# A change to a kernel

A Trainium2 kernel in Tile. Each change is traced through the code before it is run; then its result is given, and at the end why.

## The inputs

From the reference program:

~~~python
D_MODEL = 2048
BATCH = 1
SEQ = 512
DEPTH = 1
HEAD_DIM = 128
N_HEADS = D_MODEL // HEAD_DIM
N_HEADS_A = N_HEADS // 2
N_HEADS_B = N_HEADS - N_HEADS_A
WIDTH_A = N_HEADS_A * HEAD_DIM
WIDTH_B = N_HEADS_B * HEAD_DIM
DIL_CONFIGS = ((128, 1), (512, 4), (2048, 16))
DIL_BLOCK = 128
NSA_KV_GROUPS = 2
NSA_HPG = N_HEADS_B // NSA_KV_GROUPS
KV_WIDTH_B = NSA_KV_GROUPS * HEAD_DIM
CMP_BLOCK = 32
CMP_STRIDE = 16
CMP_HIDDEN = 2 * HEAD_DIM
SEL_BLOCK = 64
SEL_TOP_N = 16
SEL_FORCED_LOCAL = 2
SEL_Q_CHUNK = 64
FORCE_BONUS = 1.0e3
WIN_SIZE = 512
WIN_BLOCK = 128
N_GATES = 3
FFN_HIDDEN = -(-(8 * D_MODEL) // (3 * 256)) * 256
RMS_EPS = 1e-6
NEG_INF = -1e30
COL_SIZES = (WIDTH_A, WIDTH_A, WIDTH_A,
             WIDTH_B,
             KV_WIDTH_B, KV_WIDTH_B,
             KV_WIDTH_B, KV_WIDTH_B,
             KV_WIDTH_B, KV_WIDTH_B,
             N_HEADS_B * N_GATES)
P_IN = sum(COL_SIZES)
kernel_name = "hybrid_dilated_nsa_swiglu_block"
def setup_inputs(seed: int = 0) -> dict:
    key = jax.random.key(seed)
    ks = jax.random.split(key, 20)
    f32 = jnp.float32
    nrm = lambda k, shape, fan_in: jax.random.normal(k, shape, f32) * (fan_in ** -0.5)
    gain = lambda k, shape: 1.0 + 0.02 * jax.random.normal(k, shape, f32)
    return {
        "x": jax.random.normal(ks[0], (BATCH, SEQ, D_MODEL), f32),
        "norm1_g": gain(ks[1], (DEPTH, D_MODEL)),
        "w_in": nrm(ks[2], (DEPTH, D_MODEL, P_IN), D_MODEL),
        "cmp_pe_k": 0.1 * jax.random.normal(ks[3], (DEPTH, CMP_BLOCK, HEAD_DIM), f32),
        "cmp_w1_k": nrm(ks[4], (DEPTH, CMP_BLOCK * HEAD_DIM, CMP_HIDDEN), CMP_BLOCK * HEAD_DIM),
        "cmp_w2_k": nrm(ks[5], (DEPTH, CMP_HIDDEN, HEAD_DIM), CMP_HIDDEN),
        "cmp_pe_v": 0.1 * jax.random.normal(ks[6], (DEPTH, CMP_BLOCK, HEAD_DIM), f32),
        "cmp_w1_v": nrm(ks[7], (DEPTH, CMP_BLOCK * HEAD_DIM, CMP_HIDDEN), CMP_BLOCK * HEAD_DIM),
        "cmp_w2_v": nrm(ks[8], (DEPTH, CMP_HIDDEN, HEAD_DIM), CMP_HIDDEN),
        "grp_norm_a": gain(ks[9], (DEPTH, WIDTH_A)),
        "grp_norm_b": gain(ks[10], (DEPTH, WIDTH_B)),
        "w_out": nrm(ks[11], (DEPTH, WIDTH_A + WIDTH_B, D_MODEL), WIDTH_A + WIDTH_B),
        "norm2_g": gain(ks[12], (DEPTH, D_MODEL)),
        "w_gate": nrm(ks[13], (DEPTH, D_MODEL, FFN_HIDDEN), D_MODEL),
        "w_up": nrm(ks[14], (DEPTH, D_MODEL, FFN_HIDDEN), D_MODEL),
        "w_down": nrm(ks[15], (DEPTH, FFN_HIDDEN, D_MODEL), FFN_HIDDEN),
        "final_g": gain(ks[16], (D_MODEL,)),
    }
def setup_inputs(seed=0):
    import zlib
    import numpy as np
    out = dict(_drawn_inputs(seed))
    spreads = {}
    factors = {'norm1_g': 2.71,
     'cmp_pe_k': 8.0,
     'grp_norm_a': 15.389,
     'grp_norm_b': 15.802,
     'norm2_g': 5.2,
     'final_g': 8.433,
     'cmp_pe_v': 3.109}
    for name, (base, spread) in spreads.items():
        noise = np.random.default_rng([zlib.crc32(name.encode()), seed]).standard_normal(out[name].shape)
        drawn = base * np.exp(spread * noise) if base else spread * noise
        out[name] = __import__('jax').numpy.asarray(drawn.astype(out[name].dtype))
    for name, factor in factors.items():
        out[name] = (out[name] * factor).astype(out[name].dtype)
    return out
~~~

## The kernel

This version passes the check below. Parts that the changes do not touch are left out, as marked.

~~~python
import math
from collections import deque
from contextlib import ExitStack
import numpy as np
import concourse.bass as bass
import concourse.tile as tile
from concourse import mybir
from concourse._compat import with_exitstack
F32 = mybir.dt.float32
F32R = mybir.dt.float32r
AF = mybir.ActivationFunctionType
OP = mybir.AluOpType
S = 512
D = 2048
KB = D // 128
HD = 128
NH = 8
FF = 5632
FB = FF // 128
# ... lines 20 to 22 left out
FC = 2 * PAIRS
OWN = tuple(range(3, FB - 1, 2))
MID = tuple(range(8, 14))
END = tuple(n for n in range(KB) if n not in MID)
PASS2 = tuple(8 * b + a for a in range(8) for b in range(2))
EPS = 1e-6
# ... lines 29 to 42 stand in the diff
PAIR = 18
def plan():
    p = [("c", u) for u in range(8)]
    n = 0
    for name in ("ks", "kw", "vs", "vw"):
        for half in range(2):
            p.append(("in", name, 0, half))
            for _ in range(W1_AFTER[name][half]):
                p.append(("w1", n))
                n += 1
    for j in range(NH):
        if j == 4:
            p += [("pair", a, b, 1) for a, b in (("ks", "kw"), ("vs", "vw"))]
        p += [("pair", a, b, j) for a, b in (("qb", "qa"), ("ka", "va"))]
    for half in (1, 0):
        p += [("out", nb, half) for nb in (range(KB) if half else PASS2)]
    p += [("quad", f, q) for f in range(FB) for q in range(4)]
    p += [("dq", c, m, q) for c in range(NCH) for m in range(4) for q in range(4)]
    return p
IN_OFF = {"ks": OFF_KS, "kw": OFF_KW, "vs": OFF_VS, "vw": OFF_VW, "qb": OFF_QB, "qa": OFF_QA,
          "ka": OFF_KA, "va": OFF_VA}
@with_exitstack
def block_kernel(ctx: ExitStack, tc: tile.TileContext, xt, wst, wpr, wdn, smalls, wg, w2c, bias, ident_in, out):
# ... lines 66 to 68 left out
    pe, act, dve, pool_e, sp = nc.tensor, nc.scalar, nc.vector, nc.gpsimd, nc.sync
    base = ctx.enter_context(tc.tile_pool(name="base", bufs=1))
    wp = ctx.enter_context(tc.tile_pool(name="wp", bufs=1))
    ps = ctx.enter_context(tc.tile_pool(name="ps", bufs=1, space=bass.MemoryType.PSUM))
# ... lines 73 to 75 left out
    sm = base.tile([128, NSM], F32, name="sm")
    ident = base.tile([128, 128], F32, name="ident")
    ones = base.tile([128, 128], F32, name="ones")
    slot = {x: base.tile([128, KB * S + 64], F32R, name="a" + x) for x in "hl"}
    ah = slot["h"][:, MH:MH + KB * S].rearrange("p (a b) -> p a b", b=S)
    al = slot["l"][:, ML:ML + KB * S].rearrange("p (a b) -> p a b", b=S)
    dve.memset(ones, 1.0)
    act.activation(ident[:, :1], ones[:, :1], AF.Copy)
    warm = ps.tile([128, 512], F32, tag="misc", name="warm")
    for _ in range(12):
        pe.matmul(warm[:, :128], ones, ones, start=True, stop=True)
    raws = {}
    state = {"load": 0, "split": 0, "small": True}
    adding = {}
    done_heads = set()
    ob = scp.tile([128, KB * S], F32, name="ob")
# ... lines 92 to 94 left out
    n_units = next(u for u, d in enumerate(units) if d[0] == "quad")
    pairs = [u for u, d in enumerate(units) if d[0] == "pair"]
    small_keys = set((u, k) for u in pairs for k in ("Y", "A11", "A12", "X", "A22"))
    n_pairs = len(pairs)
    first_out = units.index(("out", 0, 1))
    loads = [(u, wst[u], None) for u in range(pairs[0])]
    for i, u in enumerate(pairs):
        a11, a12, ca, a21, a22, cb = (wpr[i, :, 128 * a:128 * b] for a, b in (
# ... lines 103 to 114 stand in the diff
    def fin(nb):
        return ("fin", nb // 2), wdn[nb:nb + 2].rearrange("n p c -> p n c"), None
    for u in range(n_units, len(units), 4):
        a11, a21, a22, a12 = (wst[u - n_pairs + q] for q in range(4))
        own = (u - n_units) // 4 in OWN
        four = {"A11": (a11, None), "Y": (a21, a22), "A12": (a12, None), "X": (a21, None if own else a11),
                "A22": (a22, None)}
        names = ("A11", "Y", "A12", "X", "A22") if own or u == n_units else ("Y", "A11", "X", "A12", "A22")
        loads += [((u, k), *four[k]) for k in names]
        if u == n_units + 4 * (FB - 1):
            loads += [fin(nb) for nb in MID[::2]]
    loads += [fin(nb) for nb in END[::2]]
    pools = {"raw": wp}
    def load_to(n):
        while state["load"] < min(n, len(loads)):
            key, src, more = loads[state["load"]]
            kind = key[0] if isinstance(key, tuple) else None
            if kind == "ob" and not done_heads >= set(range(key[1], min(key[1] + 2, (15, 7)[key[1] < 8]))):
# ... lines 133 to 176 left out
    def wsplit(n, even):
# ... lines 178 to 180 left out
        at = MH if even else WH
        return ring[n][:, at:at + 1024], ring[n][:, at + 1024:at + 2048]
    class Job:
        def __init__(self, src, n=None, part=None, prep=None, load=None, dst=None, even=False, done=(), width=1024):
            self.src, self.n, self.part, self.prep, self.load, self.dst = src, n, part, prep, load, dst
            self.even, self.done, self.width = even, done, width
        def first(self):
# ... lines 188 to 197 left out
        def second(self):
# ... lines 199 to 208 left out
        j.n, j.part = i // 2, i % 2
# ... lines 210 to 221 left out
    def mm3(o, wh, wl, mh, ml, start, stop):
        pe.matmul(o, wh, mh, start=start, stop=False)
        pe.matmul(o, wh, ml, start=False, stop=False)
        pe.matmul(o, wl, mh, start=False, stop=stop)
    def at(i, f):
        turns.setdefault(i, []).append(f)
    class Both(Job):
        def first(self):
# ... lines 230 to 233 left out
        def second(self):
# ... lines 235 to 243 left out
    class Part(Job):
        def first(self):
            self.h, self.l = (x[:, :128 * SK] for x in wsplit(self.n, self.even))
            act.activation(self.h, self.src(), AF.Copy)
    def raw_of(u, k):
        def f():
            added((u, k))
            return raws[u, k][:, :128 * SK]
        return f
    def plus(u, k):
        def f():
            y = raws[u, "Y"][:, :128 * SK]
            pool_e.tensor_tensor(y, y, raws[u, k][:, :128 * SK], op=OP.add)
            release((u, k))
        return f
    pair_at = {}
    rn = n_plain // 2
    now_at = n_plain
    for u in pairs:
        pair_at[u] = now_at
        js = {"P5": Part(raw_of(u, "Y")), "P1": Part(raw_of(u, "A11")), "P2": Part(raw_of(u, "A12")),
              "P6": Part(raw_of(u, "Y")), "C": Both(lambda u=u: raws[u, "C"], done=((u, "C"),)),
              "P7": Part(raw_of(u, "X"), done=((u, "X"),)), "P3": Part(raw_of(u, "Y"), done=((u, "Y"),)),
# ... lines 267 to 278 stand in the diff
    outs = [Job(half_of(u, k), even=True, done=(u,) if k else ()) for u in range(first_out, n_units) for k in range(2)]
    outs[1], outs[2] = outs[2], outs[1]
# ... lines 281 to 288 stand in the diff
    pos = {"half": 0}
    side_hook = [lambda: None]
    def tick():
        i = pos["half"]
        pos["half"] += 1
        if i < n_plain:
            split_to(i + (AHEAD[i] if i < len(AHEAD) else 3))
        for f in soon.pop(i, []) + turns.pop(i, []):
            f()
        load_to(i // 2 + LA if i < n_plain - 12 else len(loads))
        while lag and lag[0][0] <= i:
            lag.popleft()[1]()
        return i
    def next_half():
        i = tick()
        j = jobs[i] if i < n_plain else wide[i]
        return j.h, j.l
    def later(n, f):
        i = len(lag)
        while i and lag[i - 1][0] > pos["half"] + n:
            i -= 1
        lag.insert(i, (pos["half"] + n, f))
    def flush():
        while lag:
            lag.popleft()[1]()
    def run_unit(subs):
        for k in range(0, len(subs), 4):
            h, l = next_half()
            for s in range(4):
                o, mh, ml, st, sp_ = subs[k + s]
                mm3(o, h[:, 128 * s:128 * s + 128], l[:, 128 * s:128 * s + 128], mh, ml, st, sp_)
# ... lines 320 to 328 stand in the diff
            rs = base.tile([128, 8, 8], F32, tag="rs", name="rs", bufs=2)
            self.rs = rs
            self.v, self.y, self.z = v, y, z = rs[:, 0, :nt], rs[:, 1, :nt], rs[:, 2, :nt]
            if eps is None:
                dve.tensor_scalar(v, p[:, :32 * nt:32], 1.0 / width, EPS, op0=OP.mult, op1=OP.add)
            else:
                dve.scalar_tensor_tensor(v, p[:, :32 * nt:32], 1.0 / width, eps, op0=OP.mult, op1=OP.add)
            act.activation(y, v, AF.Sqrt)
            dve.reciprocal(y, y)
            dve.scalar_tensor_tensor(z, y, -0.5, v, op0=OP.mult, op1=OP.mult)
            dve.tensor_tensor(z, z, y, op=OP.mult)
            dve.scalar_tensor_tensor(y, z, 1.5, y, op0=OP.add, op1=OP.mult)
        def invert(self):
            dve.tensor_tensor(self.z, self.v, self.y, op=OP.mult)
            dve.tensor_scalar(self.v, self.v, EPS, None, op0=OP.mult)
    class Spread:
        def __init__(self, col, on_act=False):
            self.n = col.shape[-1]
            self.r = base.tile([128, 512], F32, tag="r", name="r", bufs=2)
            for t in range(self.n):
                r = self.r[:, 128 * t:128 * t + 128]
                if on_act:
                    act.activation(r, ident, AF.Copy, scale=col[:, t:t + 1])
                else:
                    dve.tensor_scalar(r, ident, col[:, t:t + 1], None, op0=OP.mult)
        def __call__(self, copy=True, tag="misc", bufs=1):
            pb = ps.tile([128, 512], F32, tag=tag, name="prb", bufs=bufs)
            for t in range(self.n):
                c = slice(128 * t, 128 * t + 128)
                pe.matmul(pb[:, c], ones, self.r[:, c], start=True, stop=True)
            if not copy:
                return pb
            act.activation(self.r[:, :128 * self.n], pb[:, :128 * self.n], AF.Copy)
            return self.r
    def tokens(*accs):
        return [[a[:, 128 * t:128 * t + 128] for a in accs] for t in range(accs[0].shape[-1] // 128)]
    def split_act(i, src, gain):
        act.activation(ah[:, i, :], src, AF.Copy, scale=gain)
        dve.scalar_tensor_tensor(al[:, i, :], src, gain, ah[:, i, :].bitcast(F32), op0=OP.mult,
                                 op1=OP.subtract)
    attn = ExitStack()
    ap_ = attn.enter_context(tc.tile_pool(name="attn", bufs=1))
    gates = ap_.tile([128, 4, 32], F32, name="gates")[:, :, :24]
    kc = ap_.tile([128, 64], F32, name="kc")
    acc = ap_.tile([128, 2, S], F32, name="acc")
# ... lines 374 to 381 stand in the diff
    hidt = [hidt[:, :128].rearrange("p (a r b) -> p a r b", a=2, r=1),
            hidt[:, 128:].rearrange("p (a g r b) -> p a g r b", a=2, g=2, r=3)]
    tn = {}
    for x, at_ in (("h", MH), ("l", ML)):
        t = placed(ap_, 3 * SK * 256, at_, name="t" + x).rearrange("p (n k c) -> p n k c", n=3, k=SK)
        for n, name in enumerate(("T2", "T3", "T4")):
            tn[name + x] = t[:, n]
    def tmp(name="tmp"):
        return ap_.tile([128, S], F32, tag="tmp", name=name, bufs=3)
    act.dma_start(sm, smalls)
    xc = {}
    def load_x(k):
        t = tmp("xc")
        sp.dma_start(t, xt[k])
# ... lines 396 to 399 left out
    pc = [ps.tile([128, 512], F32, tag=t, name="pc", bufs=2) for t in ("proj", "proj", "sc", "sc")]
    def square(k, x):
        t = acc[:, 0, :] if k == 0 else cp.tile([128, S], F32, tag="ku", name="xsq", bufs=2)
# ... lines 403 to 429 left out
    def kv_low():
        if pend:
            l, u, h = pend.pop()
            dve.tensor_tensor(l, u, h.bitcast(F32), op=OP.subtract)
    def kv_part(s, g, v):
        if not v:
            kv_src[0] = tmp()
# ... lines 437 to 441 left out
        u = cp.tile([128, S], F32, tag="ku", name="ku", bufs=2)
        uv = u.rearrange("p (i c) -> p i c", i=16)
        n = 32 - v
        if v:
            pool_e.memset(uv[:, :, 31:], 0.0)
        dve.tensor_tensor(uv[:, :, :n], tv[:, :, v:], sm[:, c:c + 16, None].to_broadcast([128, 16, n]), op=OP.add)
        h, l = (kvs[:, s, v, :, i, g, :] for i in range(2))
        act.activation(h, uv, AF.Copy)
        kv_low()
        pend.append((l, uv, h))
    more = deque()
    xs = {}
    t1 = {}
# ... lines 455 to 492 stand in the diff
        elif more and (len(more) > 4 or ready["t1"]):
            more.popleft()()
    kv_src = [None]
    for s in range(2):
        for g in range(2):
# ... lines 498 to 501 left out
    side_hook[0] = side
    gated = []
    def gates_in():
        gated.append(tmp())
        dve.tensor_tensor(gated[0][:48, :], pg[:48, :], r1[:48, :], op=OP.mult)
    tasks.insert(2, gates_in)
    def gates_out():
        t = gated[0]
        p = ps.tile([128, 4, 128], F32, tag="misc", name="pgt")
        for b in range(4):
            pe.transpose(p[:, b, :48], t[:48, 128 * b:128 * b + 128], ident[:48, :48])
        act.activation(gates, p[:, :, :24], AF.Copy)
# ... lines 514 to 534 left out
        pt = ps.tile([128, 512], F32, tag="misc", name="phidt")
# ... lines 536 to 549 left out
        p2 = ps.tile([128, 512], F32, tag="misc", name="pcmp")
# ... lines 551 to 564 left out
    comp = [compressed(0), compressed(1)]
# ... lines 566 to 584 left out
    hk = [0]
    dq = []
# ... lines 587 to 591 left out
    class V:
        def __init__(self, x=None):
            self.x, self.when = x, 0
        def ready(self):
            return self.x is not None and hk[0] >= self.when
        def __call__(self):
            return self.x
    def v_turn(t, tag, v, wait):
# ... lines 600 to 606 left out
        def low():
            dve.tensor_tensor(v.x[1], p, v.x[0].bitcast(F32), op=OP.subtract)
        wait(1, high)
        wait(2, low)
    SCALE = -1.0 / math.sqrt(HD)
    def load_bias(i):
        b = late["pool"].tile([128, 640], F32, tag="bias", name="bias", bufs=2)
        sp.dma_start(b, bias[i])
        return b
    class Att:
        def __init__(self, kind, uses, q, k, v, bias_t, gate, o, first, last, done=None):
            self.kind, self.uses, self.q, self.k, self.v, self.bias = kind, uses, q, k, v, bias_t
            self.gate, self.o, self.first, self.last, self.done = gate, o, first, last, done
            self.e = {}
            self.tiles = [None] if kind == "cmp" else [[3], [2], [1, 0]]
            self.s_at, self.t_at = [], []
            self.over = False
            self.when = hk[0] + 2
        def s_done(self):
            return len(self.s_at) == len(self.tiles)
        def t_done(self):
            return len(self.t_at) == len(self.tiles)
# ... lines 629 to 640 stand in the diff
            return True
        def try_s(self):
            if hk[0] < self.when:
                return False
            n = len(self.s_at)
            self.cmp_s() if self.kind == "cmp" else self.s(self.tiles[n])
            self.s_at.append(hk[0])
# ... lines 648 to 656 left out
        def s(self, tiles):
            p = ps.tile([128, 512], F32, tag="sc", name="psc", bufs=2)
# ... lines 659 to 686 left out
        def t(self, tiles):
# ... lines 688 to 694 left out
            parts = []
# ... lines 696 to 717 left out
            p = ps.tile([128, 512], F32, tag="sc", name="psc", bufs=2)
# ... lines 719 to 741 left out
        def cmp_t(self):
# ... lines 743 to 745 left out
            src = p.rearrange("p (b q) -> p b q", q=128)
            defer(1, lambda: act.activation(et_h[:96, 0:4, :], src[:96], AF.Copy))
            defer(2, lambda: dve.tensor_tensor(et_h[64:96, 0:4, :], src[64:96], et_h[64:96, 0:4, :].bitcast(F32),
                                               op=OP.subtract))
        def cmp_pv(self):
            self.o["p"] = ps.tile([128, 512], F32, tag="o", name="po")
# ... lines 752 to 754 left out
    busy = {"o": 0}
    gone_dil = [0]
    def step():
        if aux and aux[0][0]():
            aux.popleft()[1]()
            return
        if atts and atts[0].try_t():
            if atts[0].over:
                gone_dil[0] += atts.popleft().kind == "dil"
            return
        for i in range(min(3, len(atts))):
            a = atts[i]
            if not a.s_done():
                n = len(a.s_at)
# ... lines 769 to 778 stand in the diff
            if cond():
                return
            hook()
        raise RuntimeError("stuck")
    def idle():
        return gone_dil[0] == NH and not atts and not aux and not dq
    first_acc = {0: True, 1: True}
    def head_done(i, grp):
        def f(p):
            last = i % 8 == 7
            busy["o"] = hk[0] + 7
            if last:
                def put():
                    if "pairs" not in rest:
                        defer(1, put)
                    else:
                        split_act(7 if grp else 15, p, sm[:, (SM_GA, SM_GB)[grp] + 7:(SM_GA, SM_GB)[grp] + 8])
                        rest["split", grp] = True
                defer(1, put)
            else:
                out = []
                def copy():
                    out.append(base.tile([128, S], F32, tag="r", name="ost", bufs=2))
                    act.activation(out[0], p, AF.Copy)
                    act.dma_start(ob[:, S * i:S * i + S], out[0])
                    done_heads.add(i)
                defer(2, copy)
            def square():
                a = acc[:, grp, :]
                if first_acc[grp]:
                    act.activation(a, p, AF.Square)
                    first_acc[grp] = False
                    return
                t = out[0] if not last else base.tile([128, S], F32, tag="r", name="ost", bufs=2)
                act.activation(t, p, AF.Square)
                defer(1, lambda: pool_e.tensor_tensor(a, a, t, op=OP.add))
            defer(2 if last else 5, square)
        return f
    def proj_block(upto=None):
        return ps.tile([128, 512], F32, tag="proj", name="pp", bufs=2)
    live = {}
# ... lines 820 to 827 stand in the diff
        pe.matmul(o, wh, ml, start=False, stop=False, skip_group_check=True)
        pe.matmul(o, wl, mh, start=False, stop=stop, skip_group_check=True)
    xterm = {"P1": tuple(a[:, 0:SK, LO] for a in (ah, al)), "P2": tuple(a[:, SK:2 * SK, LO] for a in (ah, al)),
             "P3": tuple(a[:, SK:2 * SK, HI] for a in (ah, al)), "P5": tuple(a[:, 0:SK, HI] for a in (ah, al))}
    for name, t in (("P4", "T4"), ("P6", "T2"), ("P7", "T3")):
        xterm[name] = tuple(tn[t + x] for x in "hl")
    def pair(u, names, finish_a, finish_b):
# ... lines 835 to 838 left out
        def bank(key, tag):
            b[key] = ps.tile([128, 512], F32, tag=tag, name=key, bufs=1 if tag == "misc" else 2)
        def copy(key, o, p):
            def f():
                if key not in tl:
                    room()
                    tl[key] = tmp("t" + key)
                    live[u, key] = True
                act.activation(tl[key][:, o], p, AF.Copy)
# ... lines 848 to 886 left out
        dve.scalar_tensor_tensor(t, t, scale, r1, op0=OP.mult, op1=OP.mult)
# ... lines 888 to 891 left out
    def finish(tag, scale, free_, then, keep=False):
        def f(t, gone):
            scaled(t, scale)
            def high():
                need(free_)
                x = two(tag, MH if tag[0] == "k" else WH)
                act.activation(x[0], t, AF.Copy)
                def low():
                    dve.tensor_tensor(x[1], t, x[0].bitcast(F32), op=OP.subtract)
                    if not keep:
                        gone()
                    then(x + ((t, gone) if keep else ()))
                later(1, low)
            later(1, high)
        return f
    def finish_v(tag, scale, free_, v):
        def f(t, gone):
            scaled(t, scale)
            start = hk[0] + 1
            def run():
                v_turn(t, tag, v, defer)
                gone()
            aux.append((lambda: hk[0] > start and free_(), run))
# ... lines 915 to 962 left out
    side_hook[0] = hook
    rest = {}
# ... lines 965 to 974 left out
    def run_pair(u):
        _, a, b, j = units[u]
# ... lines 977 to 996 left out
        else:
            v = V()
            def got(k):
                need(s_free("dil"))
                atts.append(Att("dil", "dil", rest["qa"], k, v, bias_of(ba, j), None, {}, True, True, head_done(j, 0)))
# ... lines 1002 to 1005 left out
    for n, u in enumerate(pairs):
        if n == n_pairs - 1:
            t0 = pair_at[u]
            for i in range(6):
                def back(i=i):
                    k = 8 + i - i % 2
                    split_act(i, raws["ob", k][:, S * (i % 2):S * (i % 2) + S], sm[:, SM_GB + i:SM_GB + i + 1])
                    if i % 2:
                        release(("ob", k))
                at(t0 + 11 + i, back)
            def back6():
                split_act(6, raws["ob", 14][:, :S], sm[:, SM_GB + 6:SM_GB + 7])
                release(("ob", 14))
            at(n_out + 1, back6)
            for i in range(7):
                def back2(i=i):
                    k = i - i % 2
# ... lines 1023 to 1029 stand in the diff
    ORDER = ("P1", "P5", "P6", "P2", "P7", "P3", "P4")
    def quad_jobs(u, order, even, own):
        def raw(k):
            return lambda: raws[u, k]
        def comb(k, to="Y", last=True):
            def f():
                dve.tensor_tensor(raws[u, to], raws[u, to], raws[u, k], op=OP.add)
                if last:
                    release((u, k))
            return f
        r = {"P1": Job(raw("A11"), even=even), "P5": Job(raw("Y")), "P6": Job(raw("Y"), prep=comb("A11", last=not own)),
             "P2": Job(raw("A12")), "P7": Job(raw("X"), prep=comb("A11", "X") if own else None, done=((u, "X"),)),
             "P3": Job(raw("Y"), prep=comb("A12"), done=((u, "Y"),)), "P4": Job(raw("A22"), done=((u, "A22"),))}
        return [r[p] for p in order]
    def kept(i):
        def f():
            t, n = ("B11", "T1", "B21", "T4", "")[i // 2], i % 2
            return tuple(slot[t + x][:, WH + 512 * n:WH + 512 * n + 512] for x in "hl")
        return f
    sched = [("g", f, 0) for f in range(FB)] + [("mid", 0, 0)] + [("d", c, m) for c in range(NCH) for m in range(4)]
    now_at = n_wide
    for i, (kind, f, m) in enumerate(sched):
        i -= kind == "d"
        if kind == "mid":
            todo = [Job(lambda nb=nb: raws["fin", nb // 2], done=(("fin", nb // 2),)) for nb in MID[::2]]
        else:
            todo = quad_jobs(n_units + 4 * i, ORDER if i else ORDER0, i in (1, 2, FB, FB + 2) or i % 4 == 1, i in OWN)
        for job in todo:
            job.n = rn
            rn += 1
            wide[now_at] = job
            at(now_at - 4, job.first)
            at(now_at - 3, job.second)
            if job.prep:
                at(now_at - 5, job.prep)
            now_at += 2
    for i in turns:
        if i % 2 and i > n_wide - 6:
            turns[i].sort(key=lambda f: f.__name__ != "second")
    for i, nb in enumerate(END):
        job = wide[now_at] = Job(lambda nb=nb: raws["fin", nb // 2][:, 512 * (nb % 2):512 * (nb % 2) + 512],
                                 dst=kept(i), done=(("fin", nb // 2),) if nb % 2 else ())
        at(now_at - 4, job.first)
# ... lines 1073 to 1096 stand in the diff
            ffn = rest["ffn"] = ctx.enter_context(tc.tile_pool(name="ffn", bufs=1))
            for name in ("B11", "T1", "B21", "T4"):
                for x in "hl":
                    slot[name + x] = ffn.tile([128, 2048 + 64], F32R, name=name + x)
                term[name] = tuple(slot[name + x][:, at:at + 2048].rearrange("p (a b) -> p a b", b=256)
                                   for x, at in (("h", MH), ("l", ML)))
            rest["hs"] = ffn.tile([128, KB, S], F32, name="hs")
            pools["rawx"] = ffn
            free["rawx"] = 2
            for nb in range(KB):
# ... lines 1107 to 1113 stand in the diff
        if idle():
            close_attention()
    def add_b(nb, p):
        h = rest["hs"][:, nb, :]
        dve.tensor_tensor(h, h, rest["a"], op=OP.mult)
        dve.tensor_tensor(p, p, rest["q"], op=OP.mult)
        dve.tensor_tensor(h, h, p, op=OP.add)
# ... lines 1121 to 1140 stand in the diff
            pab.append((nb, p))
    rab, hs, ffn = rest["r"], rest["hs"], rest["ffn"]
    for i, name in enumerate(("T3", "T2", "B22")):
        term[name] = tuple(a[:, 4 * i:4 * i + 4, :].rearrange("p a (b c) -> p (a b) c", c=256) for a in (ah, al))
    def ft(name="ft"):
        return ffn.tile([128, S], F32, tag="ft", name=name, bufs=2)
    sacc = ft("sacc")
    def gain2(nb):
        return sm[:, SM_G2 + nb:SM_G2 + nb + 1]
    def high(name, n, src, gain=1.0):
        act.activation(term[name][0][:, n, :], src, AF.Copy, scale=gain)
    def low(name, n, src, gain=None):
        h, l = (a[:, n, :] for a in term[name])
        if gain is None:
            dve.tensor_tensor(l, src, h.bitcast(F32), op=OP.subtract)
        else:
            dve.scalar_tensor_tensor(l, src, gain, h.bitcast(F32), op0=OP.mult, op1=OP.subtract)
    def terms(nb):
        h, k, n = hs[:, nb, :], hs[:, nb % 8, :], nb % 8
        g, gk = gain2(nb), gain2(nb % 8)
        sq = ps.tile([128, S], F32, tag="sc", name="sq", bufs=2)
        t = ps.tile([128, S], F32, tag="t", name="tm", bufs=2)
# ... lines 1163 to 1201 left out
        nb = PASS2[i]
        p = out_unit(0)
        later(0, lambda nb=nb, p=p: dve.tensor_tensor(hs[:, nb, :], hs[:, nb, :], p, op=OP.add))
# ... lines 1205 to 1328 left out
    def gate0(name):
# ... lines 1330 to 1335 left out
        def g6():
# ... lines 1337 to 1340 left out
            def more():
                dve.tensor_tensor(g[:, LO], x("a"), st["r2"][:, LO], op=OP.mult)
                add(u[:, HI], u[:, LO], x("P5"))
            def rest():
# ... lines 1345 to 1365 left out
    def middle():
        def part(nb, p, job, at, blocks):
# ... lines 1368 to 1374 left out
        for k, nb in enumerate(MID):
            n = tick()
            p = ps.tile([128, 512], F32, tag=("sc", "t", "proj")[k % 3], name="pm", bufs=2)
# ... lines 1378 to 1397 left out
        act.activation(h, h, AF.Copy, scale=sm[:, SM_GF + nb:SM_GF + nb + 1])
    for kind, f, m in sched:
# ... lines 1400 to 1402 left out
        order = ORDER if kind == "d" or f else ORDER0
        for i, name in enumerate(order):
            product(kind, f, m, name)
            if kind == "d":
                down(m, name)
                k = 7 * m + i
                if f + 1 < NCH:
                    if f:
                        due = [k // 2] if k % 2 else []
                    else:
                        due = [n for n in range(14) if k == 7 + n * 3 // 2]
# ... lines 1414 to 1437 left out
    def last():
        todo = deque()
        sacc, sqt = st["sacc"], st["sqt"]
        eps = st["rs2"].v
# ... lines 1442 to 1465 left out
                p = ps.tile([128, 512], F32, tag=("proj", "sc", "t")[i % 3], name="pl", bufs=2)
# ... lines 1467 to 1501 left out
    mult = ((r <= 128).astype(np.float64) + (r % 4 == 0) + (r % 16 == 0)) * (r >= 0)
# ... lines 1503 to 1512 left out
def _layout(a):
    x = np.asarray(a["x"])[0]
    xt = np.ascontiguousarray(x.T).reshape(16, 128, 512)
# ... lines 1516 to 1520 left out
    pairs = [u for u in units if u[0] == "pair"]
    units = [u for u in units if u[0] != "pair"]
    wst = np.empty((len(units), 128, 1024), np.float32)
    def cols(w, c, half):
        return w[1024 * half:1024 * half + 1024, c:c + 128].reshape(8, 128, 128).transpose(1, 0, 2)
    for i, u in enumerate(units):
# ... lines 1527 to 1535 left out
        elif u[0] == "dq":
            _, c, m, q = u
# ... lines 1538 to 1543 left out
    for i, u in enumerate(pairs):
        for k in range(2):
            for half in range(2):
                at = 2048 * k + 1024 * half
                wpr[i, :, at:at + 1024] = cols(w_in, IN_OFF[u[1 + k]] + 128 * u[3], half).reshape(128, 1024)
    wdn = np.ascontiguousarray(wd[FC:].transpose(2, 1, 0, 3)).reshape(KB, 128, 512)
    sm = np.zeros((128, NSM), np.float32)
# ... lines 1551 to 1561 left out
def kernel(**inputs):
# ... lines 1563 to 1568 left out
    for name, a in laid.items():
        arrays[f"in_{name}_dram"] = a
        args.append(nc.dram_tensor(f"in_{name}_dram", a.shape, mybir.dt.from_np(a.dtype),
                                   kind="ExternalInput").ap())
# ... lines 1573 to 1579 left out
~~~

## The check

Each version is built for the chip and then run in the instruction-level simulator with its race detector on. The run must end, and the outputs must be finite and agree with the reference within bounds. A version can fail by a data race, a semaphore race, a deadlock, NaN or inf, wrong values, a read of memory that it has not written, or a refusal by the build. The simulator fills memory that was never written with NaN and refuses most reads of bytes that still belong to an earlier tile. Tile gives a tile its slot at its first write; tiles of one tag take their slots in the order in which the code first writes them, while other ready work may be reordered; a deadlock over slots is found when the kernel is built.

## Change 1, to the kernel above

~~~diff
--- before.py
+++ after.py
@@ -29,14 +29,14 @@
 BIG = 1e30
 TWO = 2
 AHEAD = (1, 2)
-CLOSE = (1, 2, 3, 4)
+CLOSE = (0, 1, 2)
 OFF_QA, OFF_KA, OFF_VA, OFF_QB = 0, 1024, 2048, 3072
 OFF_KC, OFF_VC, OFF_KS, OFF_VS, OFF_KW, OFF_VW, OFF_G = 4096, 4352, 4608, 4864, 5120, 5376, 5632
 SM_G1, SM_G2, SM_GF, SM_GA, SM_GB, SM_PK, SM_PV = 0, 16, 32, 48, 56, 64, 96
 NSM = 128
 NCMP = 31
 MH, ML, WH, WL = 32, 32, 16, 16
-W1_AFTER = {"ks": (0, 0), "kw": (0, 3), "vs": (4, 3), "vw": (6, 0)}
+W1_AFTER = {"ks": (0, 0), "kw": (3, 3), "vs": (4, 3), "vw": (3, 0)}
 SK = 6
 NC = KB - 2 * SK
 PLACES = {"P5": 0, "P1": 2, "P2": 4, "P6": 6, "C": 8, "P7": 12, "P3": 14, "P4": 16}
@@ -103,12 +103,13 @@
             (0, SK), (SK, 2 * SK), (2 * SK, KB), (KB, KB + SK), (KB + SK, KB + 2 * SK), (KB + 2 * SK, 2 * KB)))
         loads += [((u, "Y"), a21, a22), ((u, "A11"), a11, None), ((u, "A12"), a12, None), ((u, "C"), (ca, cb), None),
                   ((u, "X"), a21, a11), ((u, "A22"), a22, None)]
+    loads.insert(pairs[0] - 1, loads.pop(pairs[0]))
     for i in (8, 10, 12):
         loads.append((("ob", i), i, None))
     for u in range(first_out, n_units):
         if u == first_out + 1:
             loads.append((("ob", 14), 14, None))
-        i = {5: 0, 6: 2, 8: 4, 9: 6}.get(u - first_out)
+        i = {7: 0, 9: 2, 11: 4, 13: 6}.get(u - first_out)
         if i is not None:
             loads.append((("ob", i), i, None))
         loads.append((u, wst[u - n_pairs], None))
@@ -267,12 +268,13 @@
               "P4": Part(raw_of(u, "A22"), done=((u, "A22"),))}
         for name, j in js.items():
             t = now_at + PLACES[name]
-            j.n, j.even = rn, True
+            j.n, j.even = rn, name == "C"
             rn += 1
             wide[t] = j
-            at(t - 4, j.first)
-            at(t - 3, j.second)
-        at(now_at - 1, plus(u, "A11"))
+            soonest = {"P5": (-2, -1), "P1": (-1, 0)}.get(name) if u == pairs[0] else None
+            at(now_at + soonest[0] if soonest else t - 4, j.first)
+            at(now_at + soonest[1] if soonest else t - 3, j.second)
+        at(now_at - (u != pairs[0]), plus(u, "A11"))
         at(now_at + 4, plus(u, "A12"))
         now_at += PAIR
     n_out = now_at
@@ -281,8 +283,8 @@
     for i, j in enumerate(outs):
         j.n, j.part = rn + i // 2, i % 2
         wide[now_at] = j
-        at(now_at - 3, j.first)
-        at(now_at - 2, j.second)
+        at(now_at - (1 if i == 6 else 3), j.first)
+        at(now_at - (1 if i == 6 else 2), j.second)
         now_at += 1
     rn += len(outs) // 2
     n_wide = now_at
@@ -320,9 +322,9 @@
                 if s % 2:
                     side_hook[0]()
     class Rsqrt:
-        def __init__(self, cols, width, eps=None):
+        def __init__(self, cols, width, eps=None, tag="misc"):
             nt = len(cols)
-            p = ps.tile([128, 512], F32, tag="misc", name="prs")
+            p = ps.tile([128, 512], F32, tag=tag, name="prs")
             for t, accs in enumerate(cols):
                 for i, acc in enumerate(accs):
                     pe.matmul(p[:, 32 * t:32 * t + 32], acc, ones[:, :32], start=(i == 0), stop=(i == len(accs) - 1))
@@ -374,8 +376,8 @@
     cmp_ = ExitStack()
     cp = cmp_.enter_context(tc.tile_pool(name="cmp", bufs=1))
     kvs = cp.tile([128, 2, 2, 16, 2, 2, 32], F32R, name="kvs")
-    wgt = cp.tile([128, KB, 24], F32, name="wgt")
-    wgs = cp.tile([128, KB, 2, 24], F32R, name="wgs")
+    wgt = cp.tile([128, KB * 24], F32, tag="xa", name="wgt").rearrange("p (k c) -> p k c", k=KB)
+    wgs = cp.tile([128, 2 * S], F32R, tag="xb", name="wgs")[:, :KB * 48].rearrange("p (k i c) -> p k i c", k=KB, i=2)
     w2 = base.tile([128, S], F32, tag="r", name="w2", bufs=2).rearrange("p (a b) -> p a b", a=4)
     hids = cp.tile([128, 2, 256], F32, name="hids")
     hidt = cp.tile([128, 512], F32, name="hidt")
@@ -455,38 +457,52 @@
     LO, HI = slice(0, 256), slice(256, 512)
     def g1c(k):
         return sm[:, SM_G1 + k:SM_G1 + k + 1]
+    minus = cp.tile([128, SK], F32, name="minus")
+    dve.tensor_scalar(minus, sm[:, SM_G1 + SK:SM_G1 + 2 * SK], -1.0, None, op0=OP.mult)
     def x_load(n):
-        for k in (n, SK + n):
-            xs[k] = cp.tile([128, S], F32, tag="ku", name="xk", bufs=2)
-            act.dma_start(xs[k], xt[k])
+        if n % 2:
+            xs[n] = [cp.tile([128, S], F32, tag="ku", name="xk", bufs=2) for _ in range(2)]
+        else:
+            t = cp.tile([128, 2 * S], F32, tag="xb", name="xk")
+            xs[n] = [t[:, :S], t[:, S:]]
+        for k in range(2):
+            sp.dma_start(xs[n][k], xt[n + SK * k])
+    def t_gain(n):
+        u, v = xs[n]
+        act.activation(u, u, AF.Copy, scale=g1c(n))
+        act.activation(v[:, HI], v[:, HI], AF.Copy, scale=g1c(SK + n))
+        act.activation(v[:, LO], v[:, LO], AF.Copy, scale=minus[:, n:n + 1])
     def t_sums(n):
-        u, v = xs[n], xs[SK + n]
+        u, v = xs[n]
         if n % 2 == 0:
             t1[n // 2] = ps.tile([128, 512], F32, tag=("sc", "sc", "o")[n // 2], name="t1", bufs=(2, 2, 1)[n // 2])
-        act.activation(u, u, AF.Copy, scale=g1c(n))
-        t = xs["t"] = tmp("tt")
-        dve.scalar_tensor_tensor(t[:, LO], v[:, HI], g1c(SK + n), u[:, HI], op0=OP.mult, op1=OP.subtract)
-        dve.tensor_tensor(t[:, HI], t[:, LO], u[:, LO], op=OP.add)
-        dve.scalar_tensor_tensor(v[:, LO], v[:, LO], g1c(SK + n), t[:, HI], op0=OP.mult, op1=OP.subtract)
         dve.tensor_tensor(t1[n // 2][:, (LO, HI)[n % 2]], u[:, LO], u[:, HI], op=OP.subtract)
-    def t_split(n):
-        t, v = xs.pop("t"), xs[SK + n]
-        todo = (("T3", t[:, LO], 1.0), ("T2", t[:, HI], -1.0), ("T4", v[:, LO], -1.0))
-        for name, src, sign in todo:
-            act.activation(tn[name + "h"][:, n, :], src, AF.Copy, scale=sign)
-        for name, src, sign in todo:
+        pool_e.tensor_tensor(u[:, LO], u[:, HI], u[:, LO], op=OP.subtract)
+        pool_e.tensor_tensor(u[:, LO], u[:, LO], v[:, HI], op=OP.subtract)
+        pool_e.tensor_tensor(v[:, HI], v[:, HI], u[:, HI], op=OP.subtract)
+        pool_e.tensor_tensor(v[:, LO], v[:, LO], u[:, LO], op=OP.subtract)
+    def t_parts(n):
+        u, v = xs[n]
+        return ("T2", u[:, LO]), ("T3", v[:, HI]), ("T4", v[:, LO])
+    def t_high(n):
+        for name, src in t_parts(n):
+            act.activation(tn[name + "h"][:, n, :], src, AF.Copy)
+    def t_low(n):
+        for name, src in t_parts(n):
             h, l = (tn[name + x][:, n, :] for x in "hl")
-            dve.scalar_tensor_tensor(l, src, sign, h.bitcast(F32), op0=OP.mult, op1=OP.subtract)
+            pool_e.tensor_tensor(l, src, h.bitcast(F32), op=OP.subtract)
+        del xs[n]
     def t1_split(ns):
         for n in ns:
             act.activation(ah[:, n, HI], t1[n // 2][:, (LO, HI)[n % 2]], AF.Copy)
         for n in ns:
             dve.tensor_tensor(al[:, n, HI], t1[n // 2][:, (LO, HI)[n % 2]], ah[:, n, HI].bitcast(F32), op=OP.subtract)
+    order = [(x_load, 0), (None, 0), (x_load, 1), (t_gain, 0), (t_sums, 0)]
     for n in range(SK):
-        more += [lambda n=n: x_load(n), lambda n=n: t_sums(n), lambda n=n: t_split(n)]
+        order += [(t_gain, n + 1), (t_high, n), (t_sums, n + 1), (t_low, n), (x_load, n + 2)]
+    more += [lambda f=f, n=n: f(n) if f else None for f, n in order if n < SK]
     ready = {"t1": False}
-    more += [lambda: t1_split(range(3)), lambda: (t1_split(range(3, SK)), next(comp[1])),
-             lambda: None, lambda: next(comp[1])]
+    more += [lambda: t1_split(range(3)), lambda: next(comp[1]), lambda: t1_split(range(3, SK)), lambda: next(comp[1])]
     def side():
         if tasks or pend:
             task()
@@ -629,12 +645,12 @@
         def try_t(self):
             n = len(self.t_at)
             if not self.t_done():
-                if len(self.s_at) <= n or hk[0] < self.s_at[n] + 3:
+                if len(self.s_at) <= n or hk[0] < self.s_at[n] + (5 if self.kind == "cmp" else 4):
                     return False
                 self.cmp_t() if self.kind == "cmp" else self.t(self.tiles[n])
                 self.t_at.append(hk[0])
                 return True
-            if hk[0] < self.t_at[-1] + 3 or not self.v.ready() or self.first and hk[0] < busy["o"]:
+            if hk[0] < self.t_at[-1] + 4 or not self.v.ready() or self.first and hk[0] < busy["o"]:
                 return False
             self.cmp_pv() if self.kind == "cmp" else self.pv()
             self.over = True
@@ -769,10 +785,12 @@
                 if a.kind == "cmp" or all(b.kind == "cmp" or len(b.t_at) > n for b in list(atts)[:i]):
                     a.try_s()
                 return
+    def due():
+        while dq and dq[0][0] <= hk[0]:
+            dq.pop(0)[1]()
     def hook():
         hk[0] += 1
-        while dq and dq[0][0] <= hk[0]:
-            dq.pop(0)[1]()
+        due()
         step()
     def need(cond):
         for _ in range(300):
@@ -820,8 +838,10 @@
     def room():
         need(lambda: sum(live.values()) < 3)
     def slot_():
+        hk[0] += 1
+        due()
         i = tick()
-        hook()
+        step()
         return i
     def pmm(o, wh, wl, mh, ml, start, stop):
         pe.matmul(o, wh, mh, start=start, stop=False, skip_group_check=True)
@@ -1023,7 +1043,7 @@
                     split_act(8 + i, raws["ob", k][:, S * (i % 2):S * (i % 2) + S], sm[:, SM_GA + i:SM_GA + i + 1])
                     if i % 2 or i == 6:
                         release(("ob", k))
-                at(n_out + (9, 10, 11, 12, 15, 16, 18)[i], back2)
+                at(n_out + (14, 15, 18, 19, 22, 23, 26)[i], back2)
         run_pair(u)
     rest["pairs"] = True
     ORDER0 = ("P1", "P5", "P2", "P7", "P4", "P6", "P3")
@@ -1073,24 +1093,23 @@
         at(now_at - 3, job.second)
         now_at += 1
     def out_unit(half, tag="proj"):
-        p = ps.tile([128, 512], F32, tag=tag, name="pab", bufs=2)
+        p = ps.tile([128, 512], F32, tag=tag, name="pab", bufs=1 if tag == "misc" else 2)
         c = 8 - 8 * half
         run_unit([(p, ah[:, c + k, :], al[:, c + k, :], k == 0, k == 7) for k in range(8)])
         return p
     def close_attention():
-        side_hook[0] = lambda: None
         def norms():
-            r = rest["r"] = Rsqrt(tokens(acc[:, 0, :]) + tokens(acc[:, 1, :]), NH * HD)
+            r = rest["r"] = Rsqrt(tokens(acc[:, 0, :]) + tokens(acc[:, 1, :]), NH * HD, tag="o")
             r.invert()
-        def turn_a():
-            rest["a"] = Spread(rest["r"].z[:, :4])
-        def turn_q():
-            r = rest["r"]
-            rest["a"] = rest["a"](False, "o")
             dve.tensor_tensor(r.z[:, 4:], r.y[:, 4:], r.z[:, :4], op=OP.mult)
-            rest["q"] = Spread(r.z[:, 4:])
+        def turn():
+            rest["a"], rest["q"] = (Spread(rest["r"].z[:, 4 * k:4 * k + 4]) for k in range(2))
+        def both():
+            rest["a"] = rest["a"](tag="o")
+            side_hook[0] = close
         def close():
-            rest["q"] = rest["q"]()
+            side_hook[0] = lambda: None
+            rest["q"] = rest["q"](tag="o")
             assert free["rawx"] == 1
             attn.close()
             state["small"] = False
@@ -1107,7 +1126,9 @@
                 sp.dma_start(rest["hs"][:, nb, :], xt[nb])
             for nb, p in pab:
                 later(nb // 2, lambda nb=nb, p=p: add_b(nb, p))
-        for n, f in zip(CLOSE, (norms, turn_a, turn_q, close)):
+        rest["closing"] = True
+        side_hook[0] = lambda: None
+        for n, f in zip(CLOSE, (norms, turn, both)):
             later(n, f)
     def last_steps():
         hook()
@@ -1121,20 +1142,33 @@
     side_hook[0] = last_steps
     term = {}
     pab = []
-    first = [ps.tile([128, 512], F32, tag="proj", name="pab", bufs=2) for _ in range(2)]
-    for k in range(2):
-        if k:
-            need(lambda: ("split", 1) in rest)
-        run_unit([(first[n], ah[:, 4 * k + s, :], al[:, 4 * k + s, :], k == 0 and s == 0, k == 1 and s == 3)
-                  for n in range(2) for s in range(4)])
+    TAGS = ("proj", "proj", "misc", "sc", "sc", "t", "t") + ("proj", "proj", "sc", "sc", "t", "t", "proj", "proj", "sc")
+    first = [ps.tile([128, 512], F32, tag=t, name="pab", bufs=1 if t == "misc" else 2) for t in TAGS[:3]]
+    parts = {}
+    def piece(n, ks):
+        part = n, ks[0] // 4
+        if part not in parts:
+            parts[part] = next_half()
+        h, l = parts[part]
+        for k in ks:
+            c = slice(128 * (k % 4), 128 * (k % 4) + 128)
+            mm3(first[n], h[:, c], l[:, c], ah[:, k, :], al[:, k, :], k == 0, k == 7)
+            if k % 2 or k == 6:
+                side_hook[0]()
+    for n, ks in ((0, range(4)), (1, range(4)), (0, range(4, 7)), (1, range(4, 7)), (2, range(4))):
+        piece(n, ks)
+    need(lambda: ("split", 1) in rest)
+    for n, ks in ((0, (7,)), (1, (7,)), (2, range(4, 8))):
+        piece(n, ks)
     pab.extend(enumerate(first))
-    for nb in range(2, KB):
+    for nb in range(3, KB):
         if "hs" not in rest:
-            if nb == 2:
+            if nb == 3:
                 need(lambda: all(a.s_done() and hk[0] > a.s_at[-1] for a in atts))
-            if nb == 4:
+            if nb == 5 and "closing" not in rest:
                 need(idle)
-        p = out_unit(1, ("proj", "sc", "t")[nb // 2 % 3])
+                close_attention()
+        p = out_unit(1, TAGS[nb])
         if "hs" in rest:
             later(0, lambda nb=nb, p=p: add_b(nb, p))
         else:
~~~

### Trace

1. Hunks in order.
- `CLOSE` has three entries; `W1_AFTER` is redistributed among "in" units.
- `loads`: the first pair's "Y" moves one place up; the four later "ob" loads go before out units 7, 9, 11, 13.
- Pair jobs: `even` only for "C"; the first pair's P5, P1 and `plus` A11 turn later.
- Outs: job 6 splits at `now_at - 1`.
- `Rsqrt` gets a PSUM `tag`.
- `wgt` in tag "xa", `wgs` in tag "xb" (4096 B).
- T-term preparation: new `minus`, `xb`/`ku` loads, Pool subtractions, and a new order in `more`.
- `try_t` waits 4 or 5 hooks; `due` is split from `hook`; `slot_` runs `due` before `tick`.
- `back2` turns move to 14..26.
- Closing uses bank "o"; `rest["a"]` is now in SBUF; first-pass outputs follow `TAGS`, with `piece` for the first three.

2. `W1_AFTER`. Old sum: 3+4+3+6 = 16. New sum: 3+3+4+3+3 = 16. `plan()` still numbers 0..15. The first w1 now follows ks0, ks1, kw0 instead of also kw1, so `kv_part` has 12 side calls instead of 16, at two per half. The s=0 parts come first in the `kv_part` loops. The w1 body is left out; 12 calls cover the eight part tasks.

3. First pair. Is Y summed with A11 before P5 has read it, or A11 released before P1's low part? With N = `now_at`: P5.first at N-2, P5.second at N-1; P1.first at N-1, P1.second at N; `plus(u, "A11")` at N. `turns[N]` is a list in append order, and `plus` is appended after the `js` loop, so P1.second precedes the release. P6 reads Y at N+2 and N+3, before `plus` A12 at N+4. P5 is consumed at N, P1 at N+2. Closed. The moved "Y" load is still ahead of N-2, since it precedes the last plain load.

4. T-term algebra. Let u, v be gained rows. Old: T3 = vH-uH; T2 = -(vH-uH+uL); T4 = vH-uH+uL-vL. New: `v[LO]` is scaled by `minus`, giving -vL. `u[LO] = uH-uL`, then minus vH: uH-uL-vH = T2. `v[HI] = vH-uH` = T3. `v[LO] = -vL-(uH-uL-vH)` = T4. All agree. `t1` is still uL-uH, read by VectorE before Pool overwrites `u[:, LO]`; Tile tracks that WAR across engines. Pool operands are all SBUF; `l`'s sources too, so the GPSIMD ban on PSUM is kept. `minus` column n is `sm` column 6+n, the same as `g1c(SK + n)`, and `sm` is loaded by the earlier `act.dma_start(sm, smalls)`.

5. Slots of `xb` and `ku`. Order: load0, None, load1, gain0, sums0; then for n=0: gain1, high0, sums1, low0, load2; n=1: gain2, high1, sums2, low1, load3; n=5: high5, low5, the rest filtered by `n < SK`. load2 (xb, one slot) follows low0, the last reader of row 0; load3 (two `ku` slots) follows low1. `wgs`, the first holder of xb, serves the gate projection, whose result `pg` is consumed by `gates_in` in `tasks`; `more` starts only when `tasks` and `pend` are empty. No cycle. The pool grows by about 1 KiB plus `minus`; the total cannot be formed.

6. `more` length: 5*6+1 = 31, plus four gated by `ready["t1"]`. The guard `len(more) > 4` matches those four. From ks0 to the last w1 there are 7 in units, at four calls each 28, and 16 w1 units, whose body is left out, against 31 plus the tasks. The two `next(comp[1])` stand second and fourth, the positions they had before. Where `ready` is set is left out.

7. Out jobs and `piece`. The swapped order is (u0,k0), (u1,k0), (u0,k1), (u1,k1), (u2,k0), (u2,k1). Pieces take halves 0,1,2,3,4, then reuse 2 and 3 for k=7, then half 5. Each weight part matches its n and ks. `ah[6]` is read from half 2 on, and `back6` runs at tick 1. `ah[7]` is read only after `need(("split", 1))`. Start is k==0 and stop k==7 in three separate banks, so no group clears another's bits.

8. Ring lifetime: are halves 2 and 3 (ring r+1) overwritten while k=7 is outstanding? At tick 4, job 7.first creates r+3; r's reads ended with halves 0 and 1. Ring r+4 is first written at tick 5, after the k=7 matmuls. Three slots suffice, and the old schedule (half 4 split at tick 1) already needs r, r+1 and r+2 at once. Job 6's first and second at tick 5 are appended before job 7's second, whose `done` ends unit 3's raw. Fine if the release is in `second`; those lines are left out.

9. "ob" turns. ob0 loads before unit 7, whose first split is at half 11; used at 14, 15. ob2 before unit 9 (15), used at 18, 19; ob4 before 11 (19), used at 22, 23; ob6 before 13 (23), used at 26. Pass two reads `ah[8..]` from half 32. Closed.

10. Banks: proj 2, sc 2, t 2, misc 1, o 1 = 8. Units 0..6 hold proj, proj, misc, sc, sc, t, t; "o" stays for the closing work. If `need(idle)` at nb=5 closes: norms at tick 10, turn at 11, both at 12, `close` inside half 12. `add_b` of 0 and 1 at tick 13, 2, 3 and 6 at 14, 4 and 5 at 15. Unit 7 first needs proj at half 14, unit 9 sc at half 18. No bank is awaited ahead of its reader. The sc and t banks have the same guards as before (`s_done`, idle).

11. Could misc in unit 2 block attention? It is written at half 4, before idle. The pair's own misc bank is copied by short `later` calls. `v_turn`'s bank is left out; were it misc and late, a cycle would follow. The pair phase itself occupies misc, and nothing printed puts `v_turn` there.

12. Closing early: could `close` run before `pab.extend`? The last "dil" needs three scores, three turns and pv, with four hooks between stages, after the last pair, and halves n_out to n_out+4 give two hooks each; idle cannot be true in the first three halves. `Spread` holds both "r" slots until the last `add_b`; the `ost` users end before `dq` empties. `z[:, 4:]` is formed after `invert`, as before. `add_b` now reads at most one PSUM input per instruction, which the Trainium skill requires.

13. `due` is later rebound to a list in `due = [k // 2]`. Would `hook` then call a list? After `close` the side hook no longer points at `hook`, and `middle` uses `tick()`. Harmless on printed lines.

14. `slot_` and the larger gaps only shift or delay work; dependencies are Tile's, and `need` allows 300 hooks. No printed fault remains. The riskiest new access is bank misc for `first[2]`, closed by moving the closing work to `tag="o"`; the remaining doubt is hidden users of misc and SBUF space. The forecast is a pass.

Verdict before the run: it passes the check (chance of passing: 77 in 100).

### Result

The version passed the check. It also gave the right result on a Trainium2 chip.

## Why change 1 passed

A near version deadlocked:

~~~text
DeadlockException: Deadlock detected!
Tile pab_7493 (needed by I-7511, InstMatmult from kernel.py::224) is waiting for a slot of tag 'proj' of pool 'ps' (bufs=2); all of that tag's slots are held by pab_7085, pab_7086.
Tile raw_7609 (needed by I-7610, InstDMACopy from kernel.py::165) is waiting for a slot of tag 'raw' (without tag= or offset=, a tile's tag is its name) of pool 'wp' (bufs=4); all of that tag's slots are held by raw_7437, raw_7474, raw_7498, raw_7526.
If the tiles on a line above must be live at the same time, raise bufs= for their tag or give some of them another tag.
  line 1592, in kernel: with tile.TileContext(nc) as tc:
~~~

From that version to this one (the hunks that bear on the fault; 7 others are left out):

~~~diff
--- before.py
+++ after.py
@@ -30,5 +30,5 @@
 TWO = 2
 AHEAD = (1, 2)
-CLOSE = (1, 2, 3, 4)
+CLOSE = (0, 1, 2)
 OFF_QA, OFF_KA, OFF_VA, OFF_QB = 0, 1024, 2048, 3072
 OFF_KC, OFF_VC, OFF_KS, OFF_VS, OFF_KW, OFF_VW, OFF_G = 4096, 4352, 4608, 4864, 5120, 5376, 5632
@@ -1092,22 +1094,21 @@
         now_at += 1
     def out_unit(half, tag="proj"):
-        p = ps.tile([128, 512], F32, tag=tag, name="pab", bufs=2)
+        p = ps.tile([128, 512], F32, tag=tag, name="pab", bufs=1 if tag == "misc" else 2)
         c = 8 - 8 * half
         run_unit([(p, ah[:, c + k, :], al[:, c + k, :], k == 0, k == 7) for k in range(8)])
         return p
     def close_attention():
-        side_hook[0] = lambda: None
         def norms():
-            r = rest["r"] = Rsqrt(tokens(acc[:, 0, :]) + tokens(acc[:, 1, :]), NH * HD)
+            r = rest["r"] = Rsqrt(tokens(acc[:, 0, :]) + tokens(acc[:, 1, :]), NH * HD, tag="o")
             r.invert()
-        def turn_a():
-            rest["a"] = Spread(rest["r"].z[:, :4])
-        def turn_q():
-            r = rest["r"]
-            rest["a"] = rest["a"](False, "o")
             dve.tensor_tensor(r.z[:, 4:], r.y[:, 4:], r.z[:, :4], op=OP.mult)
-            rest["q"] = Spread(r.z[:, 4:])
+        def turn():
+            rest["a"], rest["q"] = (Spread(rest["r"].z[:, 4 * k:4 * k + 4]) for k in range(2))
+        def both():
+            rest["a"] = rest["a"](tag="o")
+            side_hook[0] = close
         def close():
-            rest["q"] = rest["q"]()
+            side_hook[0] = lambda: None
+            rest["q"] = rest["q"](tag="o")
             assert free["rawx"] == 1
             attn.close()
@@ -1126,5 +1127,7 @@
             for nb, p in pab:
                 later(nb // 2, lambda nb=nb, p=p: add_b(nb, p))
-        for n, f in zip(CLOSE, (norms, turn_a, turn_q, close)):
+        rest["closing"] = True
+        side_hook[0] = lambda: None
+        for n, f in zip(CLOSE, (norms, turn, both)):
             later(n, f)
     def last_steps():
@@ -1140,18 +1143,31 @@
     term = {}
     pab = []
-    first = [ps.tile([128, 512], F32, tag="proj", name="pab", bufs=2) for _ in range(2)]
-    for k in range(2):
-        if k:
-            need(lambda: ("split", 1) in rest)
-        run_unit([(first[n], ah[:, 4 * k + s, :], al[:, 4 * k + s, :], k == 0 and s == 0, k == 1 and s == 3)
-                  for n in range(2) for s in range(4)])
+    TAGS = ("proj", "proj", "misc", "sc", "sc", "t", "t") + ("proj", "proj", "sc", "sc", "t", "t", "proj", "proj", "sc")
+    first = [ps.tile([128, 512], F32, tag=t, name="pab", bufs=1 if t == "misc" else 2) for t in TAGS[:3]]
+    parts = {}
+    def piece(n, ks):
+        part = n, ks[0] // 4
+        if part not in parts:
+            parts[part] = next_half()
+        h, l = parts[part]
+        for k in ks:
+            c = slice(128 * (k % 4), 128 * (k % 4) + 128)
+            mm3(first[n], h[:, c], l[:, c], ah[:, k, :], al[:, k, :], k == 0, k == 7)
+            if k % 2 or k == 6:
+                side_hook[0]()
+    for n, ks in ((0, range(4)), (1, range(4)), (0, range(4, 7)), (1, range(4, 7)), (2, range(4))):
+        piece(n, ks)
+    need(lambda: ("split", 1) in rest)
+    for n, ks in ((0, (7,)), (1, (7,)), (2, range(4, 8))):
+        piece(n, ks)
     pab.extend(enumerate(first))
-    for nb in range(2, KB):
+    for nb in range(3, KB):
         if "hs" not in rest:
-            if nb == 2:
+            if nb == 3:
                 need(lambda: all(a.s_done() and hk[0] > a.s_at[-1] for a in atts))
-            if nb == 4:
+            if nb == 5 and "closing" not in rest:
                 need(idle)
-        p = out_unit(1, ("proj", "sc", "t")[nb // 2 % 3])
+                close_attention()
+        p = out_unit(1, TAGS[nb])
         if "hs" in rest:
             later(0, lambda nb=nb, p=p: add_b(nb, p))
~~~

The weak place is reuse of the first pass's PSUM banks. Units 0 and 1 keep theirs until `add_b`, which needs `rest["hs"]` and so `close`.

In the near version, if idleness is found in half 8 (after `need(idle)` at `nb == 4`), `CLOSE = (1, 2, 3, 4)` puts `close` at tick 13 and the first `add_b` at tick 14. Its tag rule writes unit 6 into "proj" at half 12. The message fits: pab_7493 waits for "proj", held by pab_7085 and pab_7086, likely units 0 and 1. The waiting `raw` load is likely the pile-up behind it; the message names no full cycle.

Here `TAGS` sends unit 6 to "t" and unit 7 to "proj" at half 14. `close_attention()` directly after `need(idle)`, with three offsets, gives 10, 11, 12, and `close` in half 12, so `add_b` for units 0 and 1 comes at tick 13. The closing work uses bank "o" while "misc" holds unit 2.

The earlier passing kernel had the near version's tags and offsets; its shorter `try_t` waits likely let it turn idle by half 6 (this was not measured, and the near version's waits are not printed). The rule, that when all of a tag's slots are held a bank's last reader must be issued before the next tile of that tag is written if that reader waits on work behind the write, as `add_b` does on the closing work, comes from the code and the message.

The trace in hindsight. The forecast was right. Step 10 decided it: ticks 10, 11, 12, `add_b` of 0 and 1 at 13, unit 7 at half 14; the recount agrees, and these are the lines on which the near version differs.

Step 12's hook count leaves out the hooks inside `need`, but `close` still follows `pab.extend`: even if idleness is seen in half 4, norms, turn and both fall at ticks 5, 6, 7.

Step 11 on `v_turn`'s bank, steps 2 and 6 on the w1 body and `ready`, and step 8 on the release rested on left-out lines. The result settles those doubts, and space, for the build and the simulator; on the chip only the right output is known.

To carry over. When a change delays the work that frees held PSUM banks, or alters the tags of the outputs waiting on it, count the tick at which each bank's last reader is issued against the tick at which the next tile of that tag that finds all its slots held is first written.
